# A change to a kernel

A Trainium2 kernel in Tile. Each change is traced through the code before it is run; then its result is given, and at the end why.

## The reference

~~~python
import jax, jax.numpy as jnp
from jax import lax
import numpy as np
D_MODEL = 1024
BATCH = 1
SEQ = 512
DEPTH = 2
DEC_BATCH = 8
DEC_SEQ = 1
PAST_LEN = 4096
PAGE_SIZE = 128
N_MIXERS = 2
N_HGRN = (DEPTH + 1) // 2
N_POOL = DEPTH // 2
HGRN_EXPAND = 128
HGRN_HEADS = D_MODEL // HGRN_EXPAND
HGRN_DK = HGRN_EXPAND
HGRN_DV = D_MODEL // HGRN_HEADS
HGRN_KTOT = HGRN_HEADS * HGRN_DK
HGRN_VTOT = HGRN_HEADS * HGRN_DV
HGRN_CHUNK = 32
POOL_WINDOWS = (2, 4, 8, 16)
POOL_GROUPS = len(POOL_WINDOWS)
POOL_GW = D_MODEL // POOL_GROUPS
POOL_HIST = max(POOL_WINDOWS) - 1
D_FF = 4 * D_MODEL
EPS = 1e-6
kernel_name = "hgrn2_pool_interleaved_decode_step"
def _rmsnorm(x, g):
    xf = x.astype(jnp.float32)
    y = xf * lax.rsqrt(jnp.mean(xf * xf, axis=-1, keepdims=True) + EPS) * g.astype(jnp.float32)
    return y.astype(x.dtype)
def _gated_recurrence(q, k, v, g, s0):
    B, L, H, _ = q.shape
    C = min(HGRN_CHUNK, L)
    n = -(-L // C)
    Lp = n * C
    def chunks(a):
        a = jnp.pad(a, ((0, 0), (0, Lp - L), (0, 0), (0, 0)))
        return a.reshape(B, n, C, H, a.shape[-1]).swapaxes(0, 1)
    causal = jnp.tril(jnp.ones((C, C), dtype=bool))[None, :, :, None, None]
    def step(S, blk):
        qc, kc, vc, gc = blk
        G = jnp.cumsum(gc, axis=1)
        diff = G[:, :, None] - G[:, None, :]
        decay = jnp.exp(jnp.where(causal, diff, -jnp.inf))
        A = jnp.einsum('bthd,bshd,btshd->btsh', qc, kc, decay)
        o = (jnp.einsum('btsh,bshv->bthv', A, vc)
             + jnp.einsum('bthd,bhdv->bthv', qc * jnp.exp(G), S))
        G_last = G[:, -1]
        S = (jnp.exp(G_last)[..., None] * S
             + jnp.einsum('bshd,bshv->bhdv', kc * jnp.exp(G_last[:, None] - G), vc))
        return S, o
    S, o = lax.scan(step, s0, (chunks(q), chunks(k), chunks(v), chunks(g)))
    o = o.swapaxes(0, 1).reshape(B, Lp, H, v.shape[-1])[:, :L]
    return o, S
def _hgrn2(x, s0, norm_g, w_in, lb, onorm_g, w_out):
    B, L, _ = x.shape
    u = _rmsnorm(x, norm_g)
    proj = jnp.einsum('bld,de->ble', u, w_in).astype(jnp.float32)
    q, fz, inp, og = jnp.split(proj, [HGRN_KTOT, 2 * HGRN_KTOT, 2 * HGRN_KTOT + HGRN_VTOT], axis=-1)
    q = jax.nn.silu(q) * (HGRN_DK ** -0.5)
    f = lb + (1.0 - lb) * jax.nn.sigmoid(fz)
    k = 1.0 - f
    logf = jnp.log(f)
    hd = lambda a, d: a.reshape(B, L, HGRN_HEADS, d)
    o, s_new = _gated_recurrence(hd(q, HGRN_DK), hd(k, HGRN_DK), hd(inp, HGRN_DV),
                                 hd(logf, HGRN_DK), s0.astype(jnp.float32))
    o = o * lax.rsqrt(jnp.mean(o * o, axis=-1, keepdims=True) + EPS)
    o = o.reshape(B, L, HGRN_VTOT) * onorm_g.astype(jnp.float32) * jax.nn.sigmoid(og)
    y = jnp.einsum('ble,ed->bld', o.astype(x.dtype), w_out)
    return y, s_new.astype(s0.dtype)
def _pool(x, hist, start, norm_g, w_grp, scale):
    B, L, _ = x.shape
    u = _rmsnorm(x, norm_g)
    ext = jnp.concatenate([hist.astype(jnp.float32), u.astype(jnp.float32)], axis=1)
    cs = jnp.concatenate([jnp.zeros((B, 1, D_MODEL), jnp.float32), jnp.cumsum(ext, axis=1)], axis=1)
    P = POOL_HIST
    pos = start + jnp.arange(L)
    parts = []
    for gi, w in enumerate(POOL_WINDOWS):
        sl = slice(gi * POOL_GW, (gi + 1) * POOL_GW)
        hi = cs[:, P + 1:P + 1 + L, sl]
        lo = cs[:, P + 1 - w:P + 1 - w + L, sl]
        cnt = jnp.minimum(w, pos + 1).astype(jnp.float32)[None, :, None]
        parts.append((hi - lo) / cnt)
    pooled = jnp.concatenate(parts, axis=-1)
    z = (pooled - u.astype(jnp.float32)).reshape(B, L, POOL_GROUPS, POOL_GW)
    y = jnp.einsum('blgc,gcd->blgd', z.astype(x.dtype), w_grp).reshape(B, L, D_MODEL) * scale
    return y.astype(x.dtype), ext[:, -P:].astype(hist.dtype)
def _mlp(x, norm_g, w_up, w_down):
    h = _rmsnorm(x, norm_g)
    a = jnp.square(jax.nn.relu(jnp.einsum('bld,df->blf', h, w_up)))
    return jnp.einsum('blf,fd->bld', a, w_down)
def _trunk(x, s_hgrn, hist_pool, start, lbs, params):
    (hgrn_norm, hgrn_w_in, hgrn_onorm, hgrn_w_out, pool_norm, pool_w, pool_scale,
     mlp_norm, mlp_up, mlp_down, final_norm) = params
    new_h, new_p = [], []
    for layer in range(DEPTH):
        j = layer // N_MIXERS
        if layer % N_MIXERS == 0:
            y, s = _hgrn2(x, s_hgrn[j], hgrn_norm[j], hgrn_w_in[j], lbs[j], hgrn_onorm[j], hgrn_w_out[j])
            new_h.append(s)
        else:
            y, h = _pool(x, hist_pool[j], start, pool_norm[j], pool_w[j], pool_scale[j])
            new_p.append(h)
        x = x + y
        x = x + _mlp(x, mlp_norm[layer], mlp_up[layer], mlp_down[layer])
    return _rmsnorm(x, final_norm), jnp.stack(new_h), jnp.stack(new_p)
def setup_inputs(seed: int = 0) -> dict:
    key = jax.random.key(seed)
    ks = jax.random.split(key, 20)
    nrm = lambda k, shape, s: jax.random.normal(k, shape, jnp.float32) * s
    gain = lambda k, shape: 1.0 + nrm(k, shape, 0.05)
    return {
        "x_prompt": nrm(ks[0], (BATCH, SEQ, D_MODEL), 1.0),
        "x_sample": nrm(ks[1], (DEC_BATCH, DEC_SEQ, D_MODEL), 1.0),
        "state_hgrn": nrm(ks[2], (N_HGRN, DEC_BATCH, HGRN_HEADS, HGRN_DK, HGRN_DV), 0.5),
        "state_pool": nrm(ks[3], (N_POOL, DEC_BATCH, POOL_HIST, D_MODEL), 1.0),
        "hgrn_norm": gain(ks[4], (N_HGRN, D_MODEL)),
        "hgrn_w_in": nrm(ks[5], (N_HGRN, D_MODEL, 2 * HGRN_KTOT + 2 * HGRN_VTOT), D_MODEL ** -0.5),
        "hgrn_lb": nrm(ks[6], (N_HGRN + 1, HGRN_KTOT), 0.1),
        "hgrn_onorm": gain(ks[7], (N_HGRN, HGRN_VTOT)),
        "hgrn_w_out": nrm(ks[8], (N_HGRN, HGRN_VTOT, D_MODEL), HGRN_VTOT ** -0.5),
        "pool_norm": gain(ks[9], (N_POOL, D_MODEL)),
        "pool_w": nrm(ks[10], (N_POOL, POOL_GROUPS, POOL_GW, POOL_GW), POOL_GW ** -0.5),
        "pool_scale": gain(ks[11], (N_POOL, D_MODEL)),
        "mlp_norm": gain(ks[12], (DEPTH, D_MODEL)),
        "mlp_up": nrm(ks[13], (DEPTH, D_MODEL, D_FF), D_MODEL ** -0.5),
        "mlp_down": nrm(ks[14], (DEPTH, D_FF, D_MODEL), D_FF ** -0.5),
        "final_norm": gain(ks[15], (D_MODEL,)),
    }
def reference(x_prompt, x_sample, state_hgrn, state_pool, hgrn_norm, hgrn_w_in, hgrn_lb, hgrn_onorm,
              hgrn_w_out, pool_norm, pool_w, pool_scale, mlp_norm, mlp_up, mlp_down, final_norm):
    lbs = jnp.cumsum(jax.nn.softmax(hgrn_lb.astype(jnp.float32), axis=0), axis=0)[:N_HGRN]
    params = (hgrn_norm, hgrn_w_in, hgrn_onorm, hgrn_w_out, pool_norm, pool_w, pool_scale,
              mlp_norm, mlp_up, mlp_down, final_norm)
    b = x_prompt.shape[0]
    s0 = jnp.zeros((N_HGRN, b, HGRN_HEADS, HGRN_DK, HGRN_DV), state_hgrn.dtype)
    h0 = jnp.zeros((N_POOL, b, POOL_HIST, D_MODEL), state_pool.dtype)
    y_prompt, hgrn_p, pool_p = _trunk(x_prompt, s0, h0, 0, lbs, params)
    y_sample, hgrn_s, pool_s = _trunk(x_sample, state_hgrn, state_pool, PAST_LEN, lbs, params)
    return (y_prompt, y_sample, hgrn_p, hgrn_s, pool_p, pool_s)
_drawn_inputs = setup_inputs
def setup_inputs(seed=0):
    import zlib
    import numpy as np
    out = dict(_drawn_inputs(seed))
    spreads = {}
    factors = {}
    for name, (base, spread) in spreads.items():
        noise = np.random.default_rng([zlib.crc32(name.encode()), seed]).standard_normal(out[name].shape)
        drawn = base * np.exp(spread * noise) if base else spread * noise
        out[name] = __import__('jax').numpy.asarray(drawn.astype(out[name].dtype))
    for name, factor in factors.items():
        out[name] = (out[name] * factor).astype(out[name].dtype)
    return out
~~~

## The kernel

This version passes the check below.

~~~python
from contextlib import ExitStack
import numpy as np
import concourse.bass as bass
import concourse.tile as tile
from concourse import mybir
F32 = mybir.dt.float32
F32R = mybir.dt.float32r
U8 = mybir.dt.uint8
AF = mybir.ActivationFunctionType
ALU = mybir.AluOpType
PSUM = bass.MemoryType.PSUM
P = 128
D = 1024
NT = D // P
L = 512
NB = 8
T = L + NB
HT = T // 2
H = 8
NJ = L // P
NS = NB + 1
FF = 4096
NF = FF // P
G = 8
GATED = 5
AGAIN = 3
SUMS = 2
SLOTS = 24
DEPTH = 2
STEPS, LAST_STEPS = (3, 2, 2, 1, 2, 2, 3, 2), (3, 2, 2, 1, 1, 1, 2, 1)
LATER = 4
LAST = (2, 1, 1)
HELD = 1
EARLY = 2
WARM = 14
HIST = 15
EPS = 1e-6
QS = float(P) ** -0.5
WINS = (2, 4, 8, 16)
V_HN, V_LB0, V_LB1, V_ON, V_PN, V_PS, V_M0, V_M1, V_FN = (8 * i for i in range(9))
K_ID = 0
K_INV = K_ID + P
K_END = K_INV + 4 * 16
LEVELS = (1, 4, 16)
M_LEV = {b: 384 * i for i, b in enumerate(LEVELS)}
M_END = 384 * 3
def _constants():
    n = np.zeros((P, K_END), np.float32)
    n[:, K_ID:K_ID + P] = np.eye(P)
    for i, w in enumerate(WINS):
        n[:, K_INV + 16 * i:K_INV + 16 * i + 16] = 1.0 / np.minimum(w, np.arange(16) + 1)
    m = np.zeros((P, M_END), np.float32)
    s = np.arange(P)
    for b in LEVELS:
        blk = P // (4 * b)
        one = np.zeros((P, blk, 6, b), np.float32)
        for k in range(blk):
            for i, run in enumerate((0, 1, 2, 0, 1, 0)):
                one[(s // (4 * b) == k) & (s // b % 4 == run), k, i, :] = 1
        one = one.reshape(P, 192)
        m[:, M_LEV[b]:M_LEV[b] + 384] = np.concatenate([one, one], 1)
    return n, m
def _order():
    mlp0 = 4 * H + NT
    n = 2 * G * (NF // G)
    pool = mlp0 + n
    mlp1 = pool + 2
    down = pool - NT
    out = [(i, 3 <= i < 4 * H - 2) for i in range(down + 2)]
    out += [(pool + c, None) for c in range(2)]
    out += [(i, False) for i in range(down + 2, pool)]
    out += [(i, True) for i in range(down, down + AGAIN)]
    out += [(mlp1 + m, True) for m in range(G)]
    out += [(mlp1 + m, m % 2 == 0) for m in range(G)]
    out += [(i, False) for i in range(mlp1 + G, mlp1 + n)]
    return out
class _Mix:
    def __init__(self):
        self.now = 0
        self.sides = []
        self.running = False
    def spawn(self, steps, delay=0):
        self.sides.append([self.now + delay, steps])
        if not self.running:
            self._run()
    def tick(self):
        self.now += 1
        self._run()
    def _run(self):
        self.running = True
        for side in list(self.sides):
            while side[0] <= self.now:
                try:
                    side[0] = self.now + next(side[1])
                except StopIteration:
                    self.sides.remove(side)
                    break
        self.running = False
    def drain(self):
        while self.sides:
            self.tick()
def _kernel(ctx, tc, wall, xT, vec, kst, msk, s0, hist, y_o, sp_o, ss_o, pp_o, ps_o):
    nc = tc.nc
    ctx.enter_context(tc.manual_schedule(engines={mybir.EngineType.PE}))
    cp = ctx.enter_context(tc.tile_pool(name="const", bufs=1))
    rp = ctx.enter_context(tc.tile_pool(name="raw", bufs=3))
    sp = ctx.enter_context(tc.tile_pool(name="slots", bufs=SLOTS))
    pa = ctx.enter_context(tc.tile_pool(name="pa", bufs=2, space=PSUM))
    pr = ctx.enter_context(tc.tile_pool(name="pr", bufs=4, space=PSUM))
    mix = _Mix()
    taken = [0]
    def slot(shape, name):
        taken[0] += 1
        assert taken[0] <= SLOTS, (name, taken)
        return sp.tile(shape, F32R, name=name, tag="s", bufs=SLOTS)
    def give(n):
        taken[0] -= n
    def pair(name):
        t = slot([P, 2, T], name)
        return t[:, 0, :], t[:, 1, :]
    order = _order()
    raw, ahead = [], []
    depth = [DEPTH]
    def load():
        if order:
            i, engine = order.pop(0)
            w = rp.tile([P, NT, P], F32, name="w")
            nc.sync.dma_start(w, wall[i].rearrange("p (k m) -> p k m", m=P))
            raw.append((w, engine))
    pool_w = []
    def split():
        w, engine = raw.pop(0)
        if engine is None:
            wh, wl = (pp.tile([P, NT, P], F32R, name=n, bufs=2) for n in ("poolwh", "poolwl"))
        else:
            wh, wl = slot([P, NT, P], "wh"), slot([P, NT, P], "wl")
        for k in (slice(0, NT // 2), slice(NT // 2, NT)):
            nc.scalar.copy(wh[:, k], w[:, k])
            (nc.gpsimd if engine else nc.vector).tensor_tensor(wl[:, k], w[:, k], wh[:, k], op=ALU.subtract)
        (pool_w if engine is None else ahead).append((wh, wl))
    def top_up():
        while raw and len(ahead) < depth[0] and taken[0] + 2 <= SLOTS:
            split()
        while order and len(raw) < 2:
            load()
    def weights():
        while not ahead:
            split()
        got = ahead.pop(0)
        top_up()
        return got
    def tick():
        top_up()
        mix.tick()
    vt = cp.tile([P, 72], F32, name="vt")
    kt = cp.tile([P, K_END], F32, name="kt")
    x = cp.tile([P, NT, T], F32, name="x")
    ident = kt[:, K_ID:K_ID + P]
    nc.sync.dma_start(vt, vec)
    load()
    for i in range(NT):
        nc.sync.dma_start(x[:, i, :], xT[:, i, :])
    load()
    mean_w = cp.tile([P, P], F32, name="mean_w")
    nc.vector.memset(mean_w, 1.0 / D)
    head_w = cp.tile([P, P], F32, name="head_w")
    nc.vector.memset(head_w, 1.0 / P)
    eps_t = cp.tile([P, 1], F32, name="eps_t")
    nc.vector.memset(eps_t, EPS)
    lb = cp.tile([P, 8], F32, name="lb")
    lb1 = cp.tile([P, 8], F32, name="lb1")
    lmax = cp.tile([P, 8], F32, name="lmax")
    le = cp.tile([P, 2, 8], F32, name="le")
    lsum = cp.tile([P, 8], F32, name="lsum")
    nc.vector.tensor_tensor(lmax, vt[:, V_LB0:V_LB0 + 8], vt[:, V_LB1:V_LB1 + 8], op=ALU.max)
    for i in range(2):
        nc.vector.tensor_tensor(le[:, i, :], vt[:, V_LB0 + 8 * i:V_LB0 + 8 * i + 8], lmax, op=ALU.subtract)
    nc.scalar.activation(le, le, AF.Exp)
    nc.scalar.activation(lmax[:, 0:1], eps_t, AF.Sqrt)
    nc.vector.tensor_tensor(lsum, le[:, 0, :], le[:, 1, :], op=ALU.add)
    nc.vector.reciprocal(lsum, lsum)
    nc.vector.tensor_tensor(lb, le[:, 0, :], lsum, op=ALU.mult)
    nc.vector.tensor_scalar(lb1, lb, -1.0, 1.0, op0=ALU.mult, op1=ALU.add)
    split()
    def halves(t):
        return t.rearrange("p (h n) -> p h n", h=2)
    def span(h):
        return slice(0, T) if h is None else slice(h * HT, (h + 1) * HT)
    def wide(t, h):
        return halves(t) if h is None else t[:, span(h)]
    def mm3(out, lhs, rhs, first, last):
        for n, (a, b) in enumerate(((0, 0), (0, 1), (1, 0))):
            for o, r in zip(out, rhs):
                nc.tensor.matmul(o, lhs[a], r[b], start=first and n == 0, stop=last and n == 2)
    def product(w, u, h=None):
        if h is None:
            acc = pa.tile([P, 2, 512], F32, name="acc")
            out, hs, step = [acc[:, 0, :HT], acc[:, 1, :HT]], (0, 1), 2
        else:
            acc = pr.tile([P, 512], F32, name="pr")
            out, hs, step = [acc[:, :HT]], (h,), 4
        for k in range(NT):
            mm3(out, [p[:, k, :] for p in w], [[p[:, span(i)] for p in u[k]] for i in hs], k == 0, k == NT - 1)
            if (k + 1) % step == 0:
                tick()
        return acc[:, :, :HT] if h is None else acc[:, :HT]
    def use(u, h=None):
        acc = product(weights(), u, h)
        give(2)
        return acc
    def split_norm(u, i, g, h=None):
        gc = vt[:, g + i:g + i + 1]
        s = span(h)
        nc.scalar.activation(u[0][:, s], x[:, i, s], AF.Identity, scale=gc)
        nc.vector.scalar_tensor_tensor(u[1][:, s], x[:, i, s], gc, u[0][:, s], op0=ALU.mult, op1=ALU.subtract)
    def squares(state, pool, i, h=None, sq_engine=None, add_engine=None):
        s = span(h)
        if "sum" not in state:
            state["sum"] = pool.tile([P, T], F32, name="og" if pool is hp else "sqs", bufs=1 if pool is hp else SUMS)
            state["begun"] = set()
        new = not state["begun"] & ({h, None} if h is not None else {0, 1, None})
        state["begun"].add(h)
        sq = state["sum"] if new else pool.tile([P, T], F32, name="z" if pool is hp else "sq", bufs=3 if pool is hp else 2)
        if sq_engine:
            sq_engine.tensor_tensor(sq[:, s], x[:, i, s], x[:, i, s], op=ALU.mult)
        else:
            nc.scalar.activation(sq[:, s], x[:, i, s], AF.Square)
        if not new:
            (add_engine or nc.vector).tensor_tensor(state["sum"][:, s], state["sum"][:, s], sq[:, s], op=ALU.add)
    def rstd(r, state, pool, hs=(0, 1)):
        for h in hs:
            s = span(h)
            ps = pr.tile([P, 512], F32, name="pr")
            nc.tensor.matmul(ps[:, :HT], mean_w, state["sum"][:, s], start=True, stop=True)
            t = pool.tile([P, HT], F32, name="Y" if pool is hp else "rs", bufs=5 if pool is hp else 2)
            nc.scalar.activation(t, ps[:, :HT], AF.Sqrt, bias=eps_t)
            nc.vector.reciprocal(r[:, s], t)
        yield 0
    hctx = ExitStack()
    hp = hctx.enter_context(tc.tile_pool(name="h", bufs=1))
    warm = hp.tile([P, NJ, P], F32, name="oT")[:, 0, :]
    nc.gpsimd.memset(warm, 0.0)
    ps = pr.tile([P, 512], F32, name="pr")
    for i in range(WARM):
        nc.tensor.matmul(ps[:, :P], warm, warm, start=True, stop=True)
    uin = []
    state = {}
    for i in range(NT):
        uin.append(pair("u"))
        split_norm(uin[i], i, V_HN)
    for i in range(NT):
        squares(state, hp, i, sq_engine=nc.gpsimd if i % 2 else None)
    mt = hp.tile([P, M_END], U8, name="mt")
    load()
    nc.sync.dma_start(kt, kst)
    for c in range(0, M_END, 384):
        mf = hp.tile([P, 384], F32, name="W", bufs=2)
        nc.sync.dma_start(mf, msk[:, c:c + 384])
        nc.gpsimd.tensor_copy(mt[:, c:c + 384], mf)
    v8 = hp.tile([P, H, NB], F32, name="v8")
    osm, gs8, og8, sq8 = (hp.tile([P, H, NS], F32, name=n) for n in ("osm", "gs8", "og8", "sq8"))
    A = hp.tile([P, NJ, P], F32, name="A")
    nc.gpsimd.memset(A, 0.0)
    half_w = hp.tile([P, NJ], F32, name="half_w")
    nc.gpsimd.memset(half_w, -0.5)
    on = [None] * H
    normed, came = [], []
    r1 = hp.tile([P, T], F32, name="r1")
    first = []
    def project():
        acc = first.pop(0) if first else [use(uin)]
        z = hp.tile([P, T], F32, name="z", bufs=3)
        for h, a in zip((None,) if len(acc) == 1 else (0, 1), acc):
            nc.vector.tensor_tensor(wide(z, h), a, wide(r1, h), op=ALU.mult)
        return z
    def gate_key(h, c):
        fz = project()
        sg = hp.tile([P, T], F32, name="sg", bufs=2)
        nc.scalar.activation(sg, fz, AF.Sigmoid)
        f = hp.tile([P, T], F32, name="f")
        nc.vector.tensor_scalar(f, sg, lb1[:, h:h + 1], lb[:, h:h + 1], op0=ALU.mult, op1=ALU.add)
        k = hp.tile([P, T], F32, name="k")
        nc.vector.tensor_scalar(k, f, -1.0, 1.0, op0=ALU.mult, op1=ALU.add)
        c.update(f=f, k=k, Y=[k], R=[f])
        for b in LEVELS:
            n = L // b
            R = c["R"][-1]
            R2 = hp.tile([P, n // 2], F32, name=f"R{2 * b}")
            R4 = hp.tile([P, n // 4], F32, name=f"R{4 * b}", bufs=2)
            Y2 = hp.tile([P, L], F32, name="Y", bufs=5)
            nc.vector.tensor_tensor(R2, R[:, 0:n:2], R[:, 1:n:2], op=ALU.mult)
            decay(Y2, c["Y"][-1], R, b, 0)
            decay(Y2, Y2, R2, 2 * b, 0)
            nc.vector.tensor_tensor(R4, R2[:, 0::2], R2[:, 1::2], op=ALU.mult)
            c["Y"].append(Y2)
            c["R"].append(R4)
        R = c["R"][-1]
        Y2 = hp.tile([P, L], F32, name="Y", bufs=5)
        decay(Y2, c["Y"][-1], R, 64, 0)
        c["Y"].append(Y2)
        c["R128"] = hp.tile([P, NJ], F32, name="R128", bufs=2)
        nc.vector.tensor_tensor(c["R128"], R[:, 0::2], R[:, 1::2], op=ALU.mult)
    def runs(t, b, s=2):
        return t[:, :L].rearrange("p (k s b) -> p k s b", s=s, b=b)
    def times(out, a, R):
        nc.vector.tensor_tensor(out, a, R.unsqueeze(len(out.shape) - 1).broadcast_to(out.shape), op=ALU.mult)
    def decay(out, X, R, b, side):
        a, o = runs(X, b), runs(out, b)
        times(o[:, :, side, :], a[:, :, side, :], R[:, 1 - side:L // b:2])
        if X is not out:
            nc.scalar.copy(o[:, :, 1 - side, :], a[:, :, 1 - side, :])
    def query(c):
        qz = project()
        qg = hp.tile([P, T], F32, name="sg", bufs=2)
        nc.scalar.activation(qg, qz, AF.Sigmoid)
        q = c["q"] = hp.tile([P, 1 + T], F32, name="q", bufs=2)
        nc.gpsimd.memset(q[:, 0:1], 0.0)
        nc.vector.scalar_tensor_tensor(q[:, 1:], qz, QS, qg, op0=ALU.mult, op1=ALU.mult)
        c["X"], c["W"] = [q], []
        for lev in range(2):
            moving(c, lev)
    def moving(c, lev):
        b = LEVELS[lev]
        n = L // b
        R = c["R"][lev][:, :n].rearrange("p (k s) -> p k s", s=4)
        X = runs(c["X"][-1], b, 4)
        W = hp.tile([P, n // 4, 6, b], F32, name="W", bufs=2)
        X4 = hp.tile([P, L], F32, name="X", bufs=4)
        Xo = runs(X4, b, 4)
        nc.scalar.copy(W[:, :, 0:3, :], X[:, :, 1:4, :])
        times(W[:, :, 4, :], X[:, :, 3, :], R[:, :, 2])
        times(W[:, :, 3::2, :], W[:, :, 1::3, :], R[:, :, 1:2].broadcast_to([P, n // 4, 2]))
        nc.scalar.copy(Xo[:, :, 0, :], X[:, :, 0, :])
        times(Xo[:, :, 1, :], X[:, :, 1, :], R[:, :, 0])
        times(Xo[:, :, 2:4, :], W[:, :, 3::2, :], R[:, :, 0:1].broadcast_to([P, n // 4, 2]))
        c["X"].append(X4)
        c["W"].append(W)
    def level(c, lev):
        b = LEVELS[lev]
        Y = c["Y"][lev]
        Wf = c["W"][lev].rearrange("p k s b -> p (k s b)")
        Av = A.rearrange("p j (k s b) -> p (j k) s b", s=4, b=b)
        kk = L // b // 8
        mv = mt[:, M_LEV[b]:M_LEV[b] + 384].rearrange("p (k s b) -> p k s b", s=6, b=b)
        for jj in range(2):
            ps = pr.tile([P, 512], F32, name="pr")
            for j in range(2):
                t0 = jj * 2 + j
                nc.tensor.matmul(ps[:, j * 192:(j + 1) * 192], Y[:, t0 * P:(t0 + 1) * P], Wf[:, t0 * 192:(t0 + 1) * 192], start=True, stop=True)
            pv = ps[:, :384].rearrange("p (k s b) -> p k s b", s=6, b=b)
            s = 0
            for d in range(1, 4):
                n = 4 - d
                nc.vector.copy_predicated(
                    Av[:, jj * kk:(jj + 1) * kk, d:4, :].rearrange("p k s b -> p k (s b)"),
                    mv[:, :, s:s + n, :].rearrange("p k s b -> p k (s b)"),
                    pv[:, :, s:s + n, :].rearrange("p k s b -> p k (s b)"))
                s += n
    outs, gates = {}, {}
    def recurrence(h, c):
        d = STEPS if h < H - 1 else LAST_STEPS
        yield d[0]
        level(c, 0)
        moving(c, 2)
        X128 = hp.tile([P, L], F32, name="X", bufs=4)
        decay(X128, c["X"][-1], c["R"][-1], 64, 1)
        yield d[1]
        level(c, 1)
        yield d[2]
        level(c, 2)
        yield d[3]
        v = c["v"]
        vps = pr.tile([P, NJ, P], F32, name="pr")
        for j in range(NJ):
            nc.tensor.transpose(vps[:, j, :], v[:, j * P:(j + 1) * P], ident)
        vT = hp.tile([P, NJ, P], F32, name="vT")
        nc.scalar.copy(vT, vps)
        kps = pr.tile([P, NJ, P], F32, name="pr")
        for j in range(NJ):
            nc.tensor.transpose(kps[:, j, :], c["Y"][-1][:, j * P:(j + 1) * P], ident)
        kT = hp.tile([P, NJ, P], F32, name="kT")
        nc.scalar.copy(kT, kps)
        yield d[4]
        ups = pr.tile([P, NJ, P], F32, name="pr")
        for j in range(NJ):
            nc.tensor.matmul(ups[:, j, :], kT[:, j, :], vT[:, j, :], start=True, stop=True)
        S = hp.tile([P, NJ, P], F32, name="S")
        nc.scalar.copy(S[:, 0, :], ups[:, 0, :])
        for j in range(1, NJ):
            nc.vector.scalar_tensor_tensor(S[:, j, :], S[:, j - 1, :], c["R128"][:, j:j + 1], ups[:, j, :], op0=ALU.mult, op1=ALU.add)
        nc.sync.dma_start(sp_o[:, h, :], S[:, NJ - 1, :])
        ps = pr.tile([P, 512], F32, name="pr")
        X, Y = c["X"][3], c["Y"][3]
        for j in range(NJ):
            nc.tensor.matmul(ps[:64, j * 64:(j + 1) * 64], Y[:, j * P:j * P + 64], X[:, j * P + 64:(j + 1) * P], start=True, stop=True)
        nc.scalar.copy(A[:64, :, 64:], ps[:64, :256].rearrange("p (j t) -> p j t", t=64))
        yield d[5]
        ops = pr.tile([P, NJ, P], F32, name="pr")
        for j in range(NJ):
            nc.tensor.matmul(ops[:, j, :], A[:, j, :], vT[:, j, :], start=True, stop=j == 0)
            if j:
                nc.tensor.matmul(ops[:, j, :], X128[:, j * P:(j + 1) * P], S[:, j - 1, :], start=False, stop=True)
        late_ps = pr.tile([P, 512], F32, name="pr")
        nc.tensor.matmul(late_ps[:, 0:1], S[:, NJ - 1, :], c["q"][:, L:L + 1], start=True, stop=True)
        ss = hp.tile([P, NJ], F32, name="ss", bufs=2)
        oT = hp.tile([P, NJ, P], F32, name="oT")
        for j in range(NJ):
            nc.scalar.activation(oT[:, j, :], ops[:, j, :], AF.Square, accum_out=ss[:, j:j + 1])
        ms = hp.tile([P, NJ], F32, name="ms", bufs=2)
        nc.gpsimd.tensor_scalar(ms, ss, 1.0 / P, EPS, op0=ALU.mult, op1=ALU.add)
        rs = hp.tile([P, NJ], F32, name="rs4", bufs=2)
        nc.gpsimd.tensor_tensor(rs, ms, half_w, op=ALU.pow)
        yield d[6]
        nc.vector.tensor_copy(osm[:, h, 0:1], late_ps[:, 0:1])
        came.append(h)
        if len(came) == 2 * H:
            mix.spawn(late())
        nc.vector.tensor_tensor(oT, ops, rs.unsqueeze(2).broadcast_to([P, NJ, P]), op=ALU.mult)
        yield d[7]
        ps = pr.tile([P, NJ, P], F32, name="pr")
        for j in range(NJ):
            nc.tensor.transpose(ps[:, j, :], oT[:, j, :], ident)
        o = hp.tile([P, L], F32, name="o", bufs=1)
        nc.scalar.copy(o, ps.rearrange("p j t -> p (j t)"))
        outs[h] = o
        gated(h)
    def samples(h, c):
        NH = NB // 2
        engine = [nc.gpsimd, nc.gpsimd if h < H - 1 else nc.vector]
        st = [hp.tile([P, NH, P], F32, name="st", bufs=2) for _ in range(2)]
        for a in range(2):
            nc.sync.dma_start(st[a], s0[:, h, a * NH:(a + 1) * NH])
        fkq = hp.tile([P, 3, NB], F32, name="fkq")
        for n, t in enumerate((c["f"][:, L:], c["k"][:, L:], c["q"][:, L + 1:])):
            nc.gpsimd.tensor_copy(fkq[:, n, :], t)
        yield 2
        ps = pr.tile([P, 512], F32, name="pr")
        nc.tensor.transpose(ps[:3 * NB, :P], fkq.rearrange("p n b -> p (n b)"), ident)
        rows = hp.tile([3 * NB, P], F32, name="rows")
        nc.scalar.copy(rows, ps[:3 * NB, :P])
        dr = tc.dram_tile([3 * NB, P], F32, name=f"rows{h}")
        nc.sync.dma_start(dr, rows)
        def spread(n, a):
            t = hp.tile([P, NH, P], F32, name="bc", bufs=4)
            b = n * NB + a * NH
            nc.sync.dma_start(t, dr[b:b + NH, :].unsqueeze(0).broadcast_to([P, NH, P]))
            return t
        tf, tk = ([spread(n, a) for a in range(2)] for n in range(2))
        tq = []
        last = h == H - 1
        yield 3
        nc.gpsimd.tensor_copy(v8[:, h, :], c["v"][:, L:])
        for a in range(2):
            engine[a].tensor_tensor(st[a], st[a], tf[a], op=ALU.mult)
            tq.append(spread(2, a))
            yield 0 if last else 1
        yield LAST[0] if last else 0
        for a in range(2):
            vb = v8[:, h, a * NH:(a + 1) * NH].unsqueeze(2).broadcast_to([P, NH, P])
            engine[a].tensor_tensor(tk[a], tk[a], vb, op=ALU.mult)
            engine[a].tensor_tensor(st[a], st[a], tk[a], op=ALU.add)
            nc.sync.dma_start(ss_o[:, h, a * NH:(a + 1) * NH], st[a])
            yield 0 if last else 2
        yield LAST[1] if last else 0
        for a in range(2):
            engine[a].tensor_tensor(tq[a], tq[a], st[a], op=ALU.mult)
            yield 0 if last else 1
        yield LAST[2] if last else LATER
        for a in range(2):
            nc.vector.reduce_sum(osm[:, h, 1 + a * NH:1 + (a + 1) * NH], tq[a], axis=mybir.AxisListType.X)
        came.append(h)
        if len(came) == 2 * H:
            mix.spawn(late())
    def late():
        nc.vector.tensor_tensor(sq8, osm, osm, op=ALU.mult)
        yield 1
        n = H * NS
        ps = pr.tile([P, 512], F32, name="pr")
        nc.tensor.matmul(ps[:n, 0:1], sq8.rearrange("p h n -> p (h n)"), head_w[:, 0:1], start=True, stop=True)
        nr = hp.tile([n, 1], F32, name="nr")
        nc.vector.tensor_scalar(nr, ps[:n, 0:1], EPS, None, op0=ALU.add)
        nc.gpsimd.tensor_tensor(nr, nr, half_w[:n, 0:1], op=ALU.pow)
        yield 2
        nd = hp.tile([n, n], F32, name="nd")
        nc.vector.tensor_scalar(nd, ident[:n, :n], nr, float(P), op0=ALU.mult, op1=ALU.mult)
        nps = pr.tile([P, H, NS], F32, name="pr")
        nc.tensor.matmul(nps.rearrange("p h n -> p (h n)"), head_w[:n, :], nd, start=True, stop=True)
        nc.vector.tensor_tensor(og8, osm, nps, op=ALU.mult)
        normed.append(True)
        late_out(range(H))
    def late_out(hs):
        hs = [h for h in hs if normed and on[h]]
        for h in hs:
            nc.vector.tensor_tensor(og8[:, h, :], og8[:, h, :], gs8[:, h, :], op=ALU.mult)
        for h in hs:
            nc.scalar.copy(on[h][0][:, L - 1:], og8[:, h, :])
        for h in hs:
            nc.vector.tensor_tensor(on[h][1][:, L - 1:], og8[:, h, :], on[h][0][:, L - 1:], op=ALU.subtract)
    def gate(h):
        gz = project()
        gs = hp.tile([P, T], F32, name="gs")
        nc.scalar.activation(gs, gz, AF.Sigmoid)
        nc.vector.tensor_scalar(gs8[:, h, :], gs[:, L - 1:], vt[:, V_ON + h:V_ON + h + 1], None, op0=ALU.mult)
        gates[h] = gs
        gated(h)
    def gated(h):
        if h in gates and h in outs:
            og = hp.tile([P, T], F32, name="og")
            s = slice(0, L - 1)
            nc.vector.scalar_tensor_tensor(og[:, s], outs[h][:, 1:], vt[:, V_ON + h:V_ON + h + 1], gates[h][:, s], op0=ALU.mult, op1=ALU.mult)
            on[h] = pair("on")
            nc.scalar.copy(on[h][0][:, s], og[:, s])
            nc.vector.tensor_tensor(on[h][1][:, s], og[:, s], on[h][0][:, s], op=ALU.subtract)
            late_out([h])
    mix.spawn(rstd(r1, state, hp), 9)
    first = [[use(uin)], [use(uin)]]
    w = weights()
    first.append([product(w, uin, h) for h in range(2)])
    give(2)
    for h in range(H):
        if h == HELD:
            held = ExitStack()
            held.enter_context(tc.manual_schedule(engines={mybir.EngineType.PE, mybir.EngineType.DVE}))
        c = {}
        gate_key(h, c)
        query(c)
        mix.spawn(recurrence(h, c))
        mix.spawn(samples(h, c), 1)
        c["v"] = project()
        if h < GATED:
            gate(h)
    for h in range(GATED, H):
        gate(h)
    mix.drain()
    held.close()
    give(NT)
    hctx.close()
    np_ = ctx.enter_context(tc.tile_pool(name="norm", bufs=1))
    def new_r():
        return np_.tile([P, T], F32, name="r2", bufs=2)
    u = []
    state = {}
    early = [weights() for _ in range(EARLY)]
    for h in range(2):
        for m, w in enumerate(early):
            nc.vector.tensor_tensor(x[:, m, span(h)], x[:, m, span(h)], product(w, on, h), op=ALU.add)
    give(2 * EARLY)
    for m in range(NT):
        if m >= EARLY:
            acc = use(on)
            nc.vector.tensor_tensor(halves(x[:, m, :]), halves(x[:, m, :]), acc, op=ALU.add)
        u.append(pair("u"))
        split_norm(u[m], m, V_M0)
        squares(state, np_, m)
    give(H)
    r = new_r()
    mix.spawn(rstd(r, state, np_), 3)
    mp = ctx.enter_context(tc.tile_pool(name="m", bufs=2))
    def mlp(u, r, after, full, start=None):
        for g in range(NF // G):
            a = []
            def up_part(m, h):
                acc = use(u, h)
                def rest():
                    s = span(h)
                    if len(a) == m:
                        a.append(pair("a"))
                    t = mp.tile([P, T], F32, name="t")
                    nc.vector.scalar_tensor_tensor(wide(t, h), acc, 0.0, wide(r, h), op0=ALU.max, op1=ALU.mult)
                    t2 = mp.tile([P, T], F32, name="t2")
                    nc.scalar.activation(t2[:, s], t[:, s], AF.Square)
                    nc.scalar.copy(a[m][0][:, s], t2[:, s])
                    nc.vector.tensor_tensor(a[m][1][:, s], t2[:, s], a[m][0][:, s], op=ALU.subtract)
                return rest
            def down_part(m, w, h):
                acc = product(w, a, h)
                xs = wide(x[:, m, :], h)
                nc.vector.tensor_tensor(xs, xs, acc, op=ALU.add)
            if g == 0 and start:
                start(up_part)
            else:
                for m in range(G):
                    up_part(m, None)()
            last = g == NF // G - 1
            if last:
                give(NT)
            for m in range(full if last else NT):
                down_part(m, weights(), None)
                give(2)
                if last:
                    after(m, None)
            if last:
                kept = {}
                for m in range(full, NT):
                    w = weights()
                    down_part(m, w, 0)
                    if m < AGAIN:
                        give(2)
                    else:
                        kept[m] = w
                    after(m, 0)
                depth[0] = 1
                for m in [*range(AGAIN, NT), *range(full, AGAIN)]:
                    down_part(m, kept[m] if m in kept else weights(), 1)
                    give(2)
                    after(m, 1)
                    if m == NT - 1:
                        depth[0] = DEPTH
            give(G)
    pp = ctx.enter_context(tc.tile_pool(name="pool", bufs=1))
    E = HIST + HT
    ht = pp.tile([P, NT, HIST, NB], F32, name="ht")
    nc.sync.dma_start(ht, hist)
    pe = pp.tile([P, NT, HIST + T], F32, name="pe")
    nc.gpsimd.memset(pe[:, :, :HIST], 0.0)
    ph = pp.tile([P, NT, NB], F32, name="ph")
    hsum = pp.tile([P, NT, NB], F32, name="hsum")
    for gi, w in enumerate(WINS):
        nc.vector.reduce_sum(hsum[:, 2 * gi:2 * gi + 2], ht[:, 2 * gi:2 * gi + 2, HIST - w + 1:, :].rearrange("p t j b -> p t b j"), axis=mybir.AxisListType.X)
    r_p = new_r()
    state_p, state_m, state_f = {}, {}, {}
    u1, zs = [], {}
    def unpooled(i, h):
        zh = pp.tile([P, HT + NB], F32R, name="zh", bufs=4)
        zl = pp.tile([P, HT + NB], F32R, name="zl", bufs=4)
        gc = vt[:, V_PN + i:V_PN + i + 1]
        nc.scalar.activation(zh[:, :HT], x[:, i, span(h)], AF.Identity, scale=gc)
        nc.vector.scalar_tensor_tensor(zl[:, :HT], x[:, i, span(h)], gc, zh[:, :HT], op0=ALU.mult, op1=ALU.subtract)
        if h == 1:
            nc.scalar.copy(zh[:, HT:], hsum[:, i, :])
            nc.vector.tensor_tensor(zl[:, HT:], hsum[:, i, :], zh[:, HT:], op=ALU.subtract)
        zs[i, h] = zh, zl
    def mapped(gi, h):
        n = HT + NB * h
        w = pool_w[gi // 2]
        acc = pa.tile([P, 2, 512], F32, name="acc")
        for m in range(2):
            for k in range(2):
                c = gi % 2 * 4 + m * 2 + k
                mm3([acc[:, m, :n]], [p[:, c, :] for p in w], [[p[:, :n] for p in zs[2 * gi + k, h]]], k == 0, k == 1)
        for m in range(2):
            i = 2 * gi + m
            sc = vt[:, V_PS + i:V_PS + i + 1]
            nc.scalar.activation(pe[:, i, HIST + h * HT:HIST + (h + 1) * HT], acc[:, m, :HT], AF.Identity, scale=sc)
            if h == 1:
                nc.scalar.activation(ph[:, i, :], acc[:, m, HT:n], AF.Identity, scale=sc)
        yield 0
    def windows(gi, h, n):
        w = WINS[gi]
        ii = slice(2 * gi, 2 * gi + 2)
        pg = pe[:, ii, h * HT:h * HT + E]
        xg = x[:, ii, span(h)]
        (nc.vector if h else nc.gpsimd).tensor_tensor(pg[:, :, HIST:], pg[:, :, HIST:], r_p[:, span(h)].unsqueeze(1).broadcast_to([P, 2, HT]), op=ALU.mult)
        nc.gpsimd.tensor_tensor(xg, xg, pg[:, :, HIST:], op=ALU.subtract)
        hi = E if h == 0 else HIST + L - HT
        s, d, b = pg, 1, HIST - (w - 1)
        while d < w:
            b += d
            s2 = pp.tile([P, 2, E], F32, name="s", bufs=3)
            nc.vector.tensor_tensor(s2[:, :, b:hi], s[:, :, b:hi], s[:, :, b - d:hi - d], op=ALU.add)
            s, d = s2, 2 * d
        c = w if h == 0 else 0
        nc.vector.scalar_tensor_tensor(xg[:, :, c:hi - HIST], s[:, :, HIST + c:hi], 1.0 / w, xg[:, :, c:hi - HIST], op0=ALU.mult, op1=ALU.add)
        t = pp.tile([P, 2, 16], F32, name="few", bufs=2)
        if h == 0:
            inv = kt[:, K_INV + 16 * gi:K_INV + 16 * gi + w].unsqueeze(1).broadcast_to([P, 2, w])
            nc.vector.tensor_tensor(t[:, :, :w], s[:, :, HIST:HIST + w], inv, op=ALU.mult)
            nc.vector.tensor_tensor(xg[:, :, :w], xg[:, :, :w], t[:, :, :w], op=ALU.add)
        else:
            nc.vector.tensor_tensor(t[:, :, :NB], pg[:, :, hi:], ph[:, ii, :], op=ALU.add)
            nc.vector.scalar_tensor_tensor(xg[:, :, L - HT:], t[:, :, :NB], 1.0 / w, xg[:, :, L - HT:], op0=ALU.mult, op1=ALU.add)
        for i in (2 * gi, 2 * gi + 1):
            if h == 0:
                u1.append(pair("u"))
            split_norm(u1[i], i, V_M1, h)
            squares(state_m, np_, i, h, add_engine=nc.gpsimd if h == 0 or n < 2 else nc.vector)
    def pool_states():
        n = HIST + NB
        tok = pp.tile([P, NT, n], F32, name="tok")
        nc.gpsimd.tensor_tensor(tok, x[:, :, L - HIST:], r_p[:, L - HIST:].unsqueeze(1).broadcast_to([P, NT, n]), op=ALU.mult)
        nc.gpsimd.tensor_tensor(tok, tok, vt[:, V_PN:V_PN + NT].unsqueeze(2).broadcast_to([P, NT, n]), op=ALU.mult)
        nc.sync.dma_start(pp_o, tok[:, :, :HIST])
        nc.sync.dma_start(ps_o[:, :, :HIST - 1, :], ht[:, :, 1:, :])
        nc.sync.dma_start(ps_o[:, :, HIST - 1, :], tok[:, :, HIST:])
    def pool_half(h):
        yield from rstd(r_p, state_p, np_, (h,))
        if h == 1:
            pool_states()
        for n, gi in enumerate((0, 1, 2, 3) if h == 0 else (2, 3, 0, 1)):
            yield 1 if n == 0 else 2
            windows(gi, h, n)
        if h == 0:
            r_m.append(new_r())
        mix.spawn(rstd(r_m[0], state_m, np_, (h,)), 2 if h == 0 else 10)
    done = [set(), set()]
    def after_mlp0(m, h):
        squares(state_p, np_, m, h, add_engine=nc.gpsimd)
        unpooled(m, h)
        done[h].add(m)
        if m ^ 1 in done[h]:
            mix.spawn(mapped(m // 2, h), 4)
        if len(done[h]) == NT:
            mix.spawn(pool_half(h), 3)
    r_m = []
    mlp(u, r, after_mlp0, 0)
    def start(up_part):
        for h in range(2):
            rest = None
            for m in range(G):
                after = up_part(m, h)
                if rest:
                    rest()
                rest = after
            rest()
    r_f = new_r()
    def final(h):
        yield from rstd(r_f, state_f, np_, (h,))
        for i in range(NT):
            if h == 0:
                yield 1
            y = pe[:, i, h * HT:(h + 1) * HT]
            engine = nc.gpsimd if h == 1 and i % 3 == 2 else nc.vector
            engine.tensor_tensor(y, y, r_f[:, span(h)], op=ALU.mult)
            if i % 2:
                nc.sync.dma_start(y_o[:, i - 1:i + 1, span(h)], pe[:, i - 1:i + 1, h * HT:(h + 1) * HT])
    def after_mlp1(m, h):
        squares(state_f, np_, m, h)
        s = span(h)
        nc.scalar.activation(pe[:, m, s], x[:, m, s], AF.Identity, scale=vt[:, V_FN + m:V_FN + m + 1])
        if m == NT - 1:
            mix.spawn(final(h), 3 if h == 0 else 0)
    mlp(u1, r_m[0], after_mlp1, AGAIN, start)
    mix.drain()
def _chunks(w_in, w_out, up, down, pool):
    out = []
    def cols(w, c):
        return w[:, c * P:(c + 1) * P].reshape(-1, P, P).transpose(1, 0, 2)
    for h in range(H):
        for part in (1, 0, 2):
            out.append(cols(w_in, part * H + h))
        if h < GATED:
            out.append(cols(w_in, 3 * H + h))
    for h in range(GATED, H):
        out.append(cols(w_in, 3 * H + h))
    for m in range(NT):
        out.append(cols(w_out, m))
    for layer in range(2):
        for g in range(NF // G):
            for m in range(G):
                out.append(cols(up[layer], g * G + m))
            for m in range(NT):
                out.append(cols(down[layer][g * G * P:(g + 1) * G * P], m))
        if layer == 0:
            t = pool.reshape(4, 2, P, 2, P).transpose(0, 3, 1, 2, 4).reshape(2, 8, P, P)
            out += [c.transpose(1, 0, 2) for c in t]
    return np.stack([c.reshape(P, D) for c in out])
def _columns(v):
    return np.asarray(v).reshape(-1, NT, P).transpose(2, 0, 1).reshape(P, -1)
def kernel(x_prompt, x_sample, state_hgrn, state_pool, hgrn_norm, hgrn_w_in, hgrn_lb, hgrn_onorm,
           hgrn_w_out, pool_norm, pool_w, pool_scale, mlp_norm, mlp_up, mlp_down, final_norm):
    import concourse.bacc as bacc
    from concourse.bass_utils import run_bass_kernel_spmd
    a = np.asarray
    x = np.concatenate([a(x_prompt)[0], a(x_sample)[:, 0]], 0)
    kst, msk = _constants()
    ins = {
        "wall": _chunks(a(hgrn_w_in)[0], a(hgrn_w_out)[0], a(mlp_up), a(mlp_down), a(pool_w)[0]),
        "xT": x.T.reshape(NT, P, T).transpose(1, 0, 2),
        "vec": np.concatenate([_columns(v) for v in (hgrn_norm, hgrn_lb, hgrn_onorm, pool_norm, pool_scale, mlp_norm, final_norm)], 1),
        "kst": kst,
        "msk": msk,
        "s0": a(state_hgrn)[0].transpose(3, 1, 0, 2),
        "hist": a(state_pool)[0].transpose(2, 1, 0).reshape(NT, P, HIST, NB).transpose(1, 0, 2, 3),
    }
    outs = {
        "y_o": (P, NT, T),
        "sp_o": (P, H, P),
        "ss_o": (P, H, NB, P),
        "pp_o": (P, NT, HIST),
        "ps_o": (P, NT, HIST, NB),
    }
    nc = bacc.Bacc("TRN2", target_bir_lowering=False, num_devices=1)
    ins = {n: np.ascontiguousarray(v) for n, v in ins.items()}
    args = [nc.dram_tensor(n, v.shape, mybir.dt.from_np(v.dtype), kind="ExternalInput").ap() for n, v in ins.items()]
    args += [nc.dram_tensor(n, s, F32, kind="ExternalOutput").ap() for n, s in outs.items()]
    with tile.TileContext(nc, schedule_with_timeline_sim=True) as tc:
        with ExitStack() as ctx:
            _kernel(ctx, tc, *args)
    got = run_bass_kernel_spmd(nc, [ins], core_ids=[0]).results[0]
    y = got["y_o"].transpose(1, 0, 2).reshape(D, T).T
    sp = got["sp_o"].transpose(1, 0, 2)[None, None]
    ss = got["ss_o"].transpose(2, 1, 3, 0)[None]
    pp = got["pp_o"].transpose(2, 1, 0).reshape(1, 1, HIST, D)
    ps = got["ps_o"].transpose(3, 2, 1, 0).reshape(1, NB, HIST, D)
    return tuple(np.ascontiguousarray(v) for v in (y[None, :L], y[L:, None], sp, ss, pp, ps))
~~~

## The check

Each version is built for the chip and then run in the instruction-level simulator with its race detector on. The run must end, and the outputs must be finite and agree with the reference within bounds. A version can fail by a data race, a semaphore race, a deadlock, NaN or inf, wrong values, a read of memory that it has not written, or a refusal by the build. The simulator fills memory that was never written with NaN and refuses most reads of bytes that still belong to an earlier tile. Tile gives a tile its slot at its first write; tiles of one tag take their slots in the order in which the code first writes them, while other ready work may be reordered; a deadlock over slots is found when the kernel is built. The race detector takes semaphore waits and drains, with what follows from them, as order. Queue order serves between TensorE's matmuls and transposes, except in the row-tile case below; on another engine it does not order a compute instruction's write after an earlier compute instruction's read, whatever the distance. It also counts as data races, when nothing orders them, two engines on one PSUM bank and 32-partition quadrant, reads included; two matmuls from different row tiles of one tiling mode into one bank and quadrant; and two Pool instructions in which different Q7 cores both read or both write the same 16 partitions, the cores being counted from each operand's start partition. A wait on an engine's compute instruction covers its earlier compute instructions. Most reads of SBUF or PSUM bytes last written under another tensor's name are refused, padding included.

## Change 1, to the kernel above

~~~diff
--- before.py
+++ after.py
@@ -134,9 +134,14 @@
             wh, wl = (pp.tile([P, NT, P], F32R, name=n, bufs=2) for n in ("poolwh", "poolwl"))
         else:
             wh, wl = slot([P, NT, P], "wh"), slot([P, NT, P], "wl")
-        for k in (slice(0, NT // 2), slice(NT // 2, NT)):
+        ks = slice(0, NT // 2), slice(NT // 2, NT)
+        def low(wait):
+            for k in ks:
+                yield wait
+                (nc.gpsimd if engine else nc.vector).tensor_tensor(wl[:, k], w[:, k], wh[:, k], op=ALU.subtract)
+        for k in ks:
             nc.scalar.copy(wh[:, k], w[:, k])
-            (nc.gpsimd if engine else nc.vector).tensor_tensor(wl[:, k], w[:, k], wh[:, k], op=ALU.subtract)
+        mix.spawn(low(1 if mix.now > 16 and not engine and mix.now < 230 else 0))
         (pool_w if engine is None else ahead).append((wh, wl))
     def top_up():
         while raw and len(ahead) < depth[0] and taken[0] + 2 <= SLOTS:
@@ -500,18 +505,24 @@
         gz = project()
         gs = hp.tile([P, T], F32, name="gs")
         nc.scalar.activation(gs, gz, AF.Sigmoid)
-        nc.vector.tensor_scalar(gs8[:, h, :], gs[:, L - 1:], vt[:, V_ON + h:V_ON + h + 1], None, op0=ALU.mult)
-        gates[h] = gs
-        gated(h)
+        def rest():
+            yield 1
+            nc.vector.tensor_scalar(gs8[:, h, :], gs[:, L - 1:], vt[:, V_ON + h:V_ON + h + 1], None, op0=ALU.mult)
+            gates[h] = gs
+            gated(h)
+        mix.spawn(rest())
     def gated(h):
         if h in gates and h in outs:
-            og = hp.tile([P, T], F32, name="og")
-            s = slice(0, L - 1)
-            nc.vector.scalar_tensor_tensor(og[:, s], outs[h][:, 1:], vt[:, V_ON + h:V_ON + h + 1], gates[h][:, s], op0=ALU.mult, op1=ALU.mult)
-            on[h] = pair("on")
-            nc.scalar.copy(on[h][0][:, s], og[:, s])
-            nc.vector.tensor_tensor(on[h][1][:, s], og[:, s], on[h][0][:, s], op=ALU.subtract)
-            late_out([h])
+            mix.spawn(output(h))
+    def output(h):
+        og = hp.tile([P, T], F32, name="og")
+        s = slice(0, L - 1)
+        nc.vector.scalar_tensor_tensor(og[:, s], outs[h][:, 1:], vt[:, V_ON + h:V_ON + h + 1], gates[h][:, s], op0=ALU.mult, op1=ALU.mult)
+        on[h] = pair("on")
+        nc.scalar.copy(on[h][0][:, s], og[:, s])
+        yield 1
+        nc.vector.tensor_tensor(on[h][1][:, s], og[:, s], on[h][0][:, s], op=ALU.subtract)
+        late_out([h])
     mix.spawn(rstd(r1, state, hp), 9)
     first = [[use(uin)], [use(uin)]]
     w = weights()
~~~

### Trace

1. Hunks. (a) `split()`: both `nc.scalar.copy` writes of `wh` come first. The two subtractions into `wl` (tag "s") move into a generator `low`, spawned with wait 1 if `mix.now > 16 and not engine and mix.now < 230`, else 0. (b) `gate`: the write of `gs8[:, h, :]`, `gates[h] = gs` and `gated(h)` move into `rest()`, one tick later, through a new `mix.spawn`. (c) `gated` now spawns `output(h)`, which writes `og` (one buffer) and `on[h]` (tag "s"), yields 1, then does the low half and `late_out([h])`.

2. Mixer rules. `spawn` appends `[self.now + delay, steps]` and calls `_run` only when nothing is running. `_run` iterates over `list(self.sides)`, so a side spawned from inside a side is left for the next `_run`. That next `_run` may come from a tick, or from any spawn in the main flow at the same `now`. Hunks (a) and (b) add such main-flow spawns.

3. Tick count. A full product ticks 4 times, a half product 2. `first` takes 4+4+2+2, so `now` is 12 when `recurrence(0)` is spawned; `gate(0)` ends at 16. Heads 1 to 4 take 16 ticks each: spawns at 24, 40, 56, 72, and `gate(4)` ends at 80. Heads 5 to 7 take 12 each: spawns at 88, 100, 112, and `v` of head 7 at 116. `gate(5)`, `gate(6)`, `gate(7)` end at 120, 124, 128.

4. Can a matmul be emitted before `wl` is written? `weights()` pops one pair and `top_up` at once splits another, with `depth[0]` 2. A pair split at call n is used at call n+2. `low` needs two ticks; a product between gives four. At `early = [weights() for _ in range(EARLY)]` two pops come without a tick, but those pairs were split at calls before the drain, and the pairs split there are used after the early products' ticks. Can slots run short and leave `ahead` empty? The peak is 8 + 8 + 2 + 4 = 22 of 24. At `now` 16 or below the wait is 0, and the pool weights and `kept` pairs come after 230. No early read is found.

5. Does the delayed read of `w` jam "raw"? One tile being split plus two loaded makes 3, and `bufs=3`. For data, the reader in `low` depends only on `w` and `wh`. No cycle is visible.

6. Do `gs`, `og` and `o`, each with one buffer, survive the delay? Head 0: `outs[0]` at 29, `output(0)` at the next tick, 30; `gs` of head 1 is written at 32. In general `output` comes at spawn+18 and the next `gs` at spawn+24. Head 5: `gs` at 120, `rest` at 121, `og` at 122, the low half at 123; `gs` of head 6 is emitted at 124. `og` of head 6 is emitted at 126, after the last read of `og` of head 5.

7. `o`: `outs[6]` is emitted at 100+17 = 117, ahead of the read of `outs[5]` at 122. The ScalarE copy waits for that VectorE read, holding one "pr" slot. Do VectorE's earlier instructions in held order need that slot? From 117 to 122 `recurrence(7)` emits its own "pr" tiles, with three other slots turning over, and none of them reads `o`. `o` of head 7 at 125 likewise waits for `og` of head 6 at 126. `gate(6)` itself needs nothing from `o`. No cycle is visible.

8. Is `late_out` still applied once per head? It multiplies `og8[:, h, :]` in place by `gs8[:, h, :]`, for `hs = [h for h in hs if normed and on[h]]`. In the earlier code, `on[h] = pair("on")` and `late_out([h])` ran with no yield between. Now `yield 1` separates them. If `normed.append(True)` and `late_out(range(H))` fall in that gap, head h is multiplied twice. The timing of `late` decides.

9. When does `late` start? With `LAST_STEPS` (3, 2, 2, 1, 1, 1, 2, 1) from 112, `recurrence(7)` resumes at 115, 117, 119, 120, 121, 122, 124, 125; `came.append` is at 124. `samples(7)`: 113, 115, 118, 120, 121, then `reduce_sum` at 122. `recurrence(6)` appended at 115 and `samples(6)` at 118. So the sixteenth entry arrives at 124, inside the last tick of `gate(6)`'s product, and `mix.spawn(late())` is left with time 124.

10. Still at 124, back in `gate(6)`, the new `mix.spawn(rest())` finds nothing running and calls `_run`. That starts `late`: `sq8`, `yield 1`, time 125. `rest(6)` also goes to 125. Without the new spawns `late` would have started at 125.

11. Tick 125: `recurrence(7)` sets `outs[7]`; `late` does its matmul and `nr`, `yield 2`, time 127; `rest(6)` sets `gates[6]` and, as `outs[6]` exists, spawns `output(6)`, left at time 125 and placed after `late` in `sides`. Does another spawn run it before tick 126? `gate(7)`'s `weights()` already refilled `ahead` at 124, so `top_up` splits nothing at 126. Tick 126: `output(6)` writes `og`, sets `on[6]` and yields 1, time 127.

12. Tick 127: `late` stands first. It writes `og8`, sets `normed` and calls `late_out(range(H))`; `on[6]` is set, so `og8[:, 6, :]` is multiplied by `gs8[:, 6, :]`, and `on[6]` columns `L - 1:` are written. Then `output(6)` resumes, subtracts, and calls `late_out([6])`: `normed` holds and `on[6]` is set, so `og8[:, 6, :]` is multiplied again and `on[6]` columns are rewritten. Head 6 of prompt token 511 and of all 8 samples carries (onorm · sigmoid(og)) squared, finite.

13. Head 7: `rest` at 129, `output` at 130 and 131, with `normed` already true, so once. Heads 0 to 5 finished `late_out` while `normed` was empty, so `late` covers them once.

14. Would anything report the second pass sooner? The rewrite is ordinary program-order traffic on `og8` and `on[6]` tiles, and Tile supplies its semaphores. Every byte read is written, so it is neither a race nor an unwritten read.

15. Weighing: the slot, `o`, `gs` and `wl` suspicions close. The double gating of head 6 is fixed at emission, so it holds on every schedule. A factor near 0.5 on 128 of 1024 inputs of the output projection for the 8 sample tokens shifts `y_sample` and the new pool states well past rounding. The forecast is finite wrong values.

Verdict before the run: it gives wrong values (chance of passing: 6 in 100).

### Result

The version gave wrong values.

~~~text
output 0 (1, 512, 1024): relative error 3.228e-03 (under 2e-2 is asked for); farthest at (0, 511, 939): 0.6631139516830444 for 0.34858277440071106
output 1 (8, 1, 1024): relative error 7.098e-02 (under 2e-2 is asked for); farthest at (4, 0, 571): -0.9645932912826538 for -1.2610419988632202
output 2 (1, 1, 8, 128, 128): relative error 3.534e-06 (under 2e-2 is asked for); farthest at (0, 0, 7, 17, 38): -0.8680101037025452 for -0.8680192828178406
output 3 (1, 8, 8, 128, 128): relative error 1.138e-06 (under 2e-2 is asked for); farthest at (0, 2, 2, 83, 114): 0.11329180002212524 for 0.11328480392694473
output 4 (1, 1, 15, 1024): relative error 1.813e-02 (under 2e-2 is asked for); farthest at (0, 0, 14, 95): 0.8100876808166504 for 0.5519881844520569
output 5 (1, 8, 15, 1024): relative error 1.774e-02 (under 2e-2 is asked for); farthest at (0, 6, 14, 497): -1.3488425016403198 for -1.073472261428833
~~~

## Trying a fix

Step 12 already found it: output 1's 7.098e-02 and output 0's miss at token 511 are head 6's second multiplication in `late_out`. `on[h] = pair("on")` before `yield 1` set it off; a repair must publish `on[h]` after that yield.

~~~diff
--- before.py
+++ after.py
@@ -519,8 +519,9 @@
         s = slice(0, L - 1)
         nc.vector.scalar_tensor_tensor(og[:, s], outs[h][:, 1:], vt[:, V_ON + h:V_ON + h + 1], gates[h][:, s], op0=ALU.mult, op1=ALU.mult)
-        on[h] = pair("on")
-        nc.scalar.copy(on[h][0][:, s], og[:, s])
+        hi, lo = pair("on")
+        nc.scalar.copy(hi[:, s], og[:, s])
         yield 1
-        nc.vector.tensor_tensor(on[h][1][:, s], og[:, s], on[h][0][:, s], op=ALU.subtract)
+        nc.vector.tensor_tensor(lo[:, s], og[:, s], hi[:, s], op=ALU.subtract)
+        on[h] = hi, lo
         late_out([h])
     mix.spawn(rstd(r1, state, hp), 9)
~~~

At tick 127 `late` finds `on[6]` still None and skips head 6; `output(6)` then sets it and calls `late_out([6])` with no yield between, so each head is gated once. The slot is still first written by the same copy, and the delayed subtraction stays. Only head 6's late columns move within the tick, after `og8` is written. The run reported no race or deadlock, so a hidden second fault is a small risk. Chance of passing: 95 in 100.

The patched version passed the check.

The pass bears out the cause; the patched version was not run on a chip. The patch cures the fault: setting `on[h]` and calling `late_out([h])` share one step again, and the delayed subtraction stays. Of the six outputs only output 1 is over the bound; output 0's relative error of 3.228e-03 stays under it. "a repair must publish `on[h]` after that yield" is too strong: a record in `late_out` of the heads already multiplied would also serve.

## Why change 1 failed

The rule comes from the code: an in-place product such as `og8[:, h, :]` by `gs8[:, h, :]` has to be applied once per head, and the test `normed and on[h]` does not remember that it was.

In the kernel before the change, `on[h]` and `late_out([h])` stood in one step with no yield, so `late` could not fall between. A chip would compute the same wrong product; it was not run there.

The trace in hindsight. The forecast of wrong values was right, by the true cause. Step 12 decided it, resting on the `_run` re-entry of step 10; the ticks 124, 125, 126 and 127 recount correctly.

Step 5 is false in its count: "One tile being split plus two loaded makes 3". At `early = [weights() for _ in range(EARLY)]` two splits occur with no tick between, each with wait 1, so two tiles await their subtractions while two more are loaded: four against `bufs=3`. The fourth load waits for a subtraction emitted during the first early product, which uses a pair split earlier, so no cycle forms.

Step 7 argued `o` and the "pr" slots without a full slot walk. The failing version ended with values and the patched version passed, which settles for the simulator the doubts about deadlock in steps 5 to 7.

To carry over. When a generator step gains a yield between setting a flag (`on[h]`) and the in-place update it guards, check whether another side that tests that flag can run in the gap. Recount its start tick, because an added main-flow `spawn` also runs, before the next tick, the sides that are already due.
